# A change to a kernel

A Trainium2 kernel in raw Bass. Each change is traced through the code before it is run; then its result is given, and at the end why.

## The inputs

From the reference program:

~~~python
D_MODEL = 2048
BATCH = 1
SEQ = 256
DEPTH = 2
MEM_LEN = 256
N_EVEN = (DEPTH + 1) // 2
N_ODD = DEPTH // 2
WIDTH_A = D_MODEL // 2
WIDTH_B = D_MODEL // 2
POOL_WINDOWS = (2, 4, 8, 16)
N_POOL_GROUPS = len(POOL_WINDOWS)
POOL_GROUP = WIDTH_A // N_POOL_GROUPS
HGRN_HEAD_DIM = 128
HGRN_HEADS = WIDTH_B // HGRN_HEAD_DIM
HGRN_CHUNK = 32
SB_HEAD_DIM = 128
SB_HEADS = D_MODEL // SB_HEAD_DIM
SB_BLOCK = 128
XA_HEADS = 4
XA_HEAD_DIM = D_MODEL // XA_HEADS
EVEN_IN = 2 * WIDTH_A + 4 * WIDTH_B
ODD_IN = 4 * D_MODEL
EPS = 1e-6
kernel_name = 'hybrid_pool_hgrn2_stickbreak_block'
_drawn_inputs = setup_inputs
def setup_inputs(seed: int = 0) -> dict:
    key = jax.random.key(seed)
    ks = jax.random.split(key, 20)
    f32 = jnp.float32
    nrm = lambda k, shape, s: jax.random.normal(k, shape, f32) * s
    return {
        'x': nrm(ks[0], (BATCH, SEQ, D_MODEL), 1.0),
        'mem': nrm(ks[1], (BATCH, MEM_LEN, D_MODEL), 1.0),
        'norm_mix_g': 1.0 + nrm(ks[2], (DEPTH, D_MODEL), 0.02),
        'norm_xa_g': 1.0 + nrm(ks[3], (DEPTH, D_MODEL), 0.02),
        'norm_mem_g': 1.0 + nrm(ks[4], (DEPTH, D_MODEL), 0.02),
        'final_norm_g': 1.0 + nrm(ks[5], (D_MODEL,), 0.02),
        'w_in_even': nrm(ks[6], (N_EVEN, D_MODEL, EVEN_IN), D_MODEL ** -0.5),
        'pool_w': nrm(ks[7], (N_EVEN, N_POOL_GROUPS, POOL_GROUP, POOL_GROUP), POOL_GROUP ** -0.5),
        'pool_scale': 1.0 + nrm(ks[8], (N_EVEN, WIDTH_A), 0.02),
        'hgrn_lower_bounds': nrm(ks[9], (N_EVEN + 1, WIDTH_B), 0.1),
        'hgrn_norm_g': 1.0 + nrm(ks[10], (N_EVEN, WIDTH_B), 0.02),
        'w_out_even': nrm(ks[11], (N_EVEN, WIDTH_A + WIDTH_B, D_MODEL), (WIDTH_A + WIDTH_B) ** -0.5),
        'w_in_odd': nrm(ks[12], (N_ODD, D_MODEL, ODD_IN), D_MODEL ** -0.5),
        'w_out_odd': nrm(ks[13], (N_ODD, D_MODEL, D_MODEL), D_MODEL ** -0.5),
        'xa_wq': nrm(ks[14], (DEPTH, D_MODEL, D_MODEL), D_MODEL ** -0.5),
        'xa_wkv': nrm(ks[15], (DEPTH, D_MODEL, 2 * D_MODEL), D_MODEL ** -0.5),
        'xa_wo': nrm(ks[16], (DEPTH, D_MODEL, D_MODEL), D_MODEL ** -0.5),
    }
def setup_inputs(seed=0):
    import zlib
    import numpy as np
    out = dict(_drawn_inputs(seed))
    spreads = {}
    factors = {'norm_xa_g': 8.0,
     'norm_mem_g': 8.0,
     'final_norm_g': 2.742,
     'pool_scale': 8.0,
     'hgrn_norm_g': 7.436}
    for name, (base, spread) in spreads.items():
        noise = np.random.default_rng([zlib.crc32(name.encode()), seed]).standard_normal(out[name].shape)
        drawn = base * np.exp(spread * noise) if base else spread * noise
        out[name] = __import__('jax').numpy.asarray(drawn.astype(out[name].dtype))
    for name, factor in factors.items():
        out[name] = (out[name] * factor).astype(out[name].dtype)
    return out
~~~

## The kernel

This version passes the check below. Parts that the changes do not touch are left out, as marked.

~~~python
from contextlib import ExitStack
import concourse.bass as bass
from concourse import mybir
ALU = mybir.AluOpType
ACT = mybir.ActivationFunctionType
AX = mybir.AxisListType
F32 = mybir.dt.float32
F32R = mybir.dt.float32r
P = 128
D = 2048
S = 256
KT = D // P
CH = 256
NP = 4
KP = KT // NP
EPS = 1e-6
HC = 32
NHC = S // HC
HEAD = 128
XA_HEADS = 4
# ... lines 21 to 37 left out
C_KV0, C_POOL, C_GATE, C_HGRN, C_OUT0, C_XQ0, C_OX0 = 0, 16, 20, 24, 40, 48, 56
C_KV1, C_SB, C_OUT1, C_XQ1, C_OX1, C_END = 64, 80, 112, 120, 128, 136
def build(nc, x, mem, params, consts, inv_count, final_gain, pool_w, w_in_even, w_out_even, w_in_odd, w_out_odd,
          xa_wq, xa_wkv, xa_wo, out, stop=None):
    with ExitStack() as ctx:
# ... lines 43 to 49 left out
        ypair = sb("ypair", [P, KT, 2, S], F32R)
        xT = sb("xT", [P, KT, S])
        xkT = sb("xkT", [P, KT, S])
# ... lines 53 to 58 left out
        tmp = sb("tmp", [P, 2, 2, S])
        mrs = sb("mrs", [P, S + 2])
# ... lines 61 to 63 left out
        xq_qp = xq_v.rearrange("p m h n -> p (m h n)").rearrange("p (k h n) -> p k h n", k=4, h=2)
        SCR = 8192
        scratch = sb("scratch", [P, SCR])
        ps = ctx.enter_context(nc.psum_tensor("ps", [P, 8, 512], F32))
# ... lines 68 to 73 left out
        def view(off, *shape):
# ... lines 75 to 78 left out
            v = scratch[:, off:off + n]
            if len(shape) == 2:
                v = v.rearrange("p (a b) -> p a b", a=shape[0])
            if len(shape) == 3:
# ... lines 83 to 88 stand in the diff
        rs_col2 = rs_col.unsqueeze(2).to_broadcast([P, 2, S])
        mrs_row2 = mrs[:, 0:S].unsqueeze(1).to_broadcast([P, 2, S])
        eps = small[:, 10:11]
        xa_negmax, xa_sum, xa_rsum = small[:, 4:6], small[:, 6:8], small[:, 8:10]
        lb, oml = small[:, 16:24], small[:, 24:32]
        lb_t0, lb_t1 = small[:, 32:40], small[:, 40:48]
        in_sq = scratch[:, 0:NP * KP * S].rearrange("p (q n) -> p q n", q=NP)
# ... lines 96 to 98 left out
        hg_ke, hg_eb, hg_kt = view(2048, 2, S), view(2560, 2, S), view(3072, 2, S)
        hg_q, hg_ken, hg_i = view(3584, 2, S), view(4096, 4, P), view(4608, 2, S)
        hg_sc, hg_o, hg_sq = view(4096, 4, P), view(5120, 2, S), view(5632, 4, P)
# ... lines 102 to 107 stand in the diff
        xq_q, xq_e = view(0, 4, S), view(1024, 2, S)
        sb_q, sb_k, sb_v, sb_sg = view(0, 2, S), view(512, 2, S), view(1024, 2, S), view(1536, 2, S)
        sb_l, sb_sp, sb_a = view(2048, 2, 3 * P), view(2816, 2, 3 * P), view(3584, 2, 3 * P)
        sb_rc, sb_at = view(4352, 2, 3 * P), view(5120, 2, 3 * P)
        par_in, const_in, x_in, pool_in, out_done = (sem(n) for n in ("par_in", "const_in", "x_in", "pool_in", "out_done"))
        mem_in = [sem(f"mem_in{p}") for p in range(NP)]
        raw_in = [sem(f"raw_in{p}") for p in range(NP)]
        head_mem = [sem(f"head_mem{g}") for g in range(len(GROUPS))]
        head_w = [[sem(f"head_w{g}{j}") for j in range(2)] for g in range(len(GROUPS))]
        hi_ready = sem("hi_ready")
        lo_ready = sem("lo_ready")
        piece_done = sem("piece_done")
# ... lines 120 to 127 stand in the diff
            xa_q xa_qhi xa_qlo xa_khi xa_klo xa_vhi xa_vlo xa_ptlo xa_scores xa_max xa_exp xa_rs xa_p xa_ptr xa_pt xa_pv xa_hi
            sb_qr sb_kr sb_z sb_abs sb_exp sb_ln sb_sp0 sb_sp1 sb_cum sb_log sb_tr sb_at sb_aexp sb_am sb_vr sb_av sb_gate sb_gsig sb_gg sb_y
            cs_zero row_done fin_gain fin_sq fin_part fin_mean fin_root fin_rs""".split()
        s = {n: sem(n) for n in names}
        fin_out = [[sem(f"fin_out{half}{r}") for r in range(2)] for half in range(2)]
        def head_slot(g, j):
            a, b = GROUPS[g]
            w = (2 * (a // KP) + j) % NP
# ... lines 136 to 144 left out
        W_q, W_kv, W_o = ([wview(w[l]) for l in range(2)] for w in (xa_wq, xa_wkv, xa_wo))
        @block.sync
        def _(sp):
            def load_chunk(c, w, col):
                for p in range(NP):
                    sp.wait_ge(lo_ready, c * 4 + (p + 1))
                    sp.dma_start(raw[:, p], w[:, KP * p:KP * (p + 1), bass.ds(col, CH)]).then_inc(raw_in[p], 16)
            def plain(c0, w, n_chunks, first=0):
# ... lines 153 to 166 stand in the diff
                sp.wait_ge(lo_ready, c * 4 + (p + 1))
                sp.dma_start(raw[:, p], w[:, KP * p:KP * (p + 1), col:col + CH]).then_inc(raw_in[p], 16)
            for g, (a, b) in enumerate(GROUPS):
                if g >= 3:
                    sp.dma_start(xkT[:, a:b, :], mem[:, a:b, :]).then_inc(head_mem[g], 16)
                for j in range(2):
                    if a >= 2 * KP:
# ... lines 174 to 188 stand in the diff
            plain(C_POOL, W_ine, 8)
            with sp.Fori(0, 4, 1) as it:
                for j, base in enumerate((3, 4, 2, 5)):
                    load_chunk(it * 4 + (C_HGRN + j), W_ine, it * CH + base * WIDTH)
            plain(C_OUT0, W_oute, 8)
            plain(C_XQ0, W_q[0], 8)
            plain(C_OX0, W_o[0], 8)
# ... lines 196 to 203 stand in the diff
            plain(C_OUT1, W_outo, 8)
            plain(C_XQ1, W_q[1], 8)
            sp.wait_ge(s["sb_tr"], 16)
            sp.dma_start(fin_gain, final_gain).then_inc(s["fin_gain"], 16)
            wide(C_OX1, W_o[1], 0)
            for r in range(2):
                for half in (1, 0):
                    cols = slice(half * D // 2, (half + 1) * D // 2)
                    sp.wait_ge(fin_out[half][r], 2)
                    sp.dma_start(out[0, r * P:(r + 1) * P, cols], xv[:, r, cols]).then_inc(out_done, 16)
            sp.wait_ge(out_done, 64)
        @block.tensor
        def _(pe):
            mm, tr = nc.tensor.matmul, nc.tensor.transpose
            def piece(c, parity, p, operand, mode, ready=None, evacuated=1):
                if p == 0:
                    pe.wait_ge(evac_done, c + evacuated)
                pe.wait_ge(lo_ready, c * 4 + (p + 5))
                if ready is not None:
                    pe.wait_ge(ready[0], ready[1] + 2 * (p + 1))
# ... lines 224 to 231 left out
                last.then_inc(piece_done, 1)
            def chunk(c, parity, operand, mode, ready=None, hooks=(), evacuated=1):
                for p in range(NP):
                    piece(c, parity, p, operand, mode, ready, evacuated)
                    for at, work in hooks:
                        if at == p:
                            work()
            def stats(n, columns=False):
                pe.wait_ge(s["acc_ready"], n)
                if n > 1:
                    pe.wait_ge(s["rs_raw"], n - 1)
                bank = ps[:, 7, :]
                last = mm(bank[:, 0:S], ones, acc[:, 0, :], start=True, stop=not columns, skip_group_check=True)
                for r in range(2 if columns else 0):
# ... lines 246 to 263 stand in the diff
                        for r in range(2):
                            last = mm(ps[:, 2 * (e % 2) + r, :].rearrange("p (b n) -> p b n", b=2),
                                      ypair[:, k, x_part, r * P:(r + 1) * P],
                                      wpair[:, KP * p + 2 * a:KP * p + 2 * a + 2, w_part, :],
                                      start=(k == 0 and x_part == w_part), stop=(k == KT - 1 and x_part == 1))
                last.then_inc(piece_done, 1)
# ... lines 270 to 284 left out
            def last_stage(c0, ready):
                hooks = attend_hooks(XA_HEADS, XA_HEADS - 1, at=0)
# ... lines 287 to 313 left out
            def out_stage(c0, ready, heads=None, hooks=()):
                if heads is not None:
                    hooks = attend_hooks(heads, XA_HEADS - 1, at=0)
# ... lines 317 to 329 left out
            def attend_hooks(base, h, at):
                n = h + (base + 1)
                def scores():
                    pe.wait_ge(s["xa_klo"], n)
                    pe.wait_ge(ypair_ready, h * 2 + (40 if base else 16))
                    for half in range(2):
                        pe.wait_ge(s["xa_qlo"], n * 2 + (half - 1))
# ... lines 337 to 344 stand in the diff
                def turn():
                    pe.wait_ge(s["xa_p"], n)
                    for m in range(2):
# ... lines 348 to 370 left out
            pe.wait_ge(s["zero_ready"], 1)
            for n in range(10):
                mm(ps[:, 7, 0:P], sq[:, 0, 0:P], sq[:, 0, 0:P], start=True, stop=True, skip_group_check=True)
            for g, (a, b) in enumerate(GROUPS):
                for j in range(2):
                    w, kk = head_slot(g, j)
                    if head_ends(g):
                        pe.wait_ge(ypair_ready, 2 * (a // KP + 1))
                        pe.wait_ge(lo_ready, 2 * (a // KP) + j + 5)
                    else:
                        pe.wait_ge(s["mem_lo"], head_parts(g, 0) // 2 + 1)
                        pe.wait_ge(s["lo_part"], head_parts(g, j))
                    for k in range(a, b):
                        for t in range(2):
                            mm(ps[:, 2 * j + t, :], wpair[:, KP * w + k % KP, 0, t * P:(t + 1) * P],
                               ypair[:, k].rearrange("p h n -> p (h n)"), start=(k == 0), stop=False)
                        for t in range(2):
                            last = mm(ps[:, 2 * j + t, S:2 * S], wpair[:, KP * w + k % KP, 1, t * P:(t + 1) * P],
                                      ypair[:, k, 0], start=False, stop=(k == KT - 1))
                    if head_ends(g):
                        last.then_inc(piece_done, 1)
            chunk(2, 0, ypair, "T", hooks=((1, lambda: (
# ... lines 393 to 399 stand in the diff
                else:
                    chunk(c, c % 2, xpair, "T")
            def pool_product(g):
                def work():
                    pe.wait_ge(pool_in, 32)
                    pe.wait_ge(s["mixed_ready"], g + 1)
                    if g >= 2:
                        pe.wait_ge(s["pool_y"], 2 * (g - 1))
                    for b in range(2):
                        for t in range(2):
                            last = mm(ps[:, 4 + g % 2, b * S:(b + 1) * S], pool_wt[:, g, t, b * P:(b + 1) * P],
                                      pool_u[:, 2 * g + t, :], start=(t == 0), stop=(t == 1), skip_group_check=True)
                    last.then_inc(s["pool_mm"], 1)
# ... lines 413 to 445 left out
            def hgrn_tail(it, at, turn_at):
                def outputs():
# ... lines 448 to 453 left out
                    for h in range(2):
                        for n in range(1, NHC):
                            a, band = 2 * h + n // 4, (n % 4) * HC
# ... lines 457 to 466 left out
            hgrn(0, False)
            with pe.Fori(1, 4, 1) as it:
                hgrn(it, True)
# ... lines 470 to 478 stand in the diff
                    for h in range(2):
                        mm(ps[:, 4 + h, 0:P], sb_q[:, h, 0:P], sb_k[:, h, 0:P],
                           start=True, stop=False, skip_group_check=True)
                        mm(ps[:, 4 + h, P:3 * P], sb_q[:, h, P:S], sb_k[:, h, :],
# ... lines 483 to 508 left out
        def _(act):
            fn = nc.scalar.activation
# ... lines 511 to 514 left out
            def slot(c, steps=(), convert=True, swapped=False):
                for p in range(NP):
                    if convert:
                        split_hi(c + 1, p, 1 if swapped and p == NP - 1 else 0)
                    for at, work in steps:
                        if at == p:
                            work()
            def rs_root(n, dst=rs, width=S + 2):
# ... lines 523 to 531 left out
            def out_stage(c0, heads=None, pair=True, steps=(), after=None):
                def hi(it, j):
                    def work():
                        act.wait_ge(s["xg_ready"], n_xg + it * 2 + (j + 1))
                        k = it * 4 + 2 * j
                        fn(xpair[:, bass.ds(k, 2), 0, :], out_xg, ACT.Copy).then_inc(s["xg_hi"], 1)
# ... lines 538 to 551 left out
            def attend(base, h, at):
# ... lines 553 to 559 left out
                def values_hi():
                    act.wait_ge(s["xa_pv"], (n - 1) * 2)
                    fn(xq_v[:, :, 0], xv[:, :, bass.ds(h * 512, 512)], ACT.Copy).then_inc(s["xa_vhi"], 1)
                def copy_pt():
                    act.wait_ge(s["xa_ptr"], n)
                    fn(xq_pt[:, :, 0], ps[:, 5, :].rearrange("p (a b) -> p a b", a=2), ACT.Copy).then_inc(s["xa_pt"], 1)
                def hi():
                    for b in range(2):
                        act.wait_ge(s["xa_pv"], n * 2 + (b - 1))
                        fn(ypair[:, bass.ds(h * 4 + 2 * b, 2), 0, :],
                           ps[:, 6 + b, :].rearrange("p (a b) -> p a b", a=2), ACT.Copy).then_inc(s["xa_hi"], 1)
                return ((at, exps), (at, values_hi), (at + 1, copy_pt), (at + 2, hi))
# ... lines 572 to 578 stand in the diff
                slot(c0 + 1, ((2, keys_hi(base, 0)),))
                with act.Fori(1, XA_HEADS, 1) as it:
                    slot(it * 2 + c0, attend(base, it - 1, at=1))
                    slot(it * 2 + (c0 + 1), ((2, keys_hi(base, it)),))
            for g in range(3):
                at = slice(*GROUPS[g])
                act.dma_start(xkT[:, at, :], mem[:, at, :]).then_inc(head_mem[g], 16)
                if g == 0:
                    act.dma_start(par[:], params).then_inc(par_in, 16)
            act.wait_ge(s["eps_ready"], 1)
            fn(xa_sum[:, 0:1], eps, ACT.Copy)
            act.wait_ge(par_in, 16)
            for g, (a, b) in enumerate(GROUPS):
                act.wait_ge(head_mem[g], 16)
                for k in range(a, b):
                    fn(ypair[:, k, 0, :], xkT[:, k, :], ACT.Copy, scale=prm("mem0", k, 1)).then_inc(s["mem_hi"], 1)
                for j in range(2):
                    act.wait_ge(head_w[g][j], 16)
                    act.wait_ge(piece_done, 2 * (a // KP) + j + 1)
                    w, kk = head_slot(g, j)
                    fn(wpair[:, KP * w + kk.start:KP * w + kk.stop, 0, :], raw[:, w, kk], ACT.Copy).then_inc(
# ... lines 600 to 610 left out
            def x_hi(p):
                def work():
                    act.wait_ge(x_in, 64)
                    features_hi(xpair, xT, "mix0", p)
                return work
            def x_squares(p):
                def work():
                    act.wait_ge(s["acc_ready"], 1)
                    squares(xT, p)
# ... lines 620 to 639 left out
            def hgrn(it, pipelined):
# ... lines 641 to 657 left out
                def gate():
                    act.wait_ge(s["hg_gate"], it + 1)
                    fn(hg_sg, tmp[:, 1], ACT.Sigmoid).then_inc(s["hg_gsig"], 1)
# ... lines 661 to 665 left out
            def hgrn_tail(it, at, turn_at):
                def output_squares():
# ... lines 668 to 673 left out
                    fn(hg_rs, hg_ss, ACT.Ln, scale=1.0 / HEAD, bias=eps).then_inc(s["hg_r0"], 1)
                    act.wait_ge(s["hg_r0"], it + 1)
                    fn(hg_rs, hg_rs, ACT.Exp, scale=-0.5).then_inc(s["hg_r1"], 1)
                def output_hi():
                    act.wait_ge(s["hg_y1"], it + 1)
                    fn(ypair[:, bass.ds(it * 2 + 8, 2), 0, :], hg_o, ACT.Copy).then_inc(s["y_hi"], 1)
                return ((at, output_squares), (turn_at, output_hi))
            hgrn(0, False)
# ... lines 682 to 687 stand in the diff
                    act.wait_ge(mem_in[p], 16)
                    act.wait_ge(piece_done, (C_OX0 + 8) * 4 + (p + 1))
                    features_hi(ypair, xkT, "mem1", p)
                return work
            out_stage(C_OX0, heads=0, after=tuple((p, mem1_hi(p)) for p in range(NP)))
            slot(C_KV1)
            slot(C_KV1 + 1, ((2, lambda: rs_root(4)),))
# ... lines 695 to 697 left out
            with act.Fori(0, 8, 1) as it:
                def softplus():
                    nc.scalar.preload_act_table_set("natural_log_exp_and_others")
                    for h in range(2):
                        act.wait_ge(s["sb_z"], it * 2 + (h + 1))
                        fn(sb_l[:, h, :], ps[:, 4 + h, 0:3 * P], ACT.Abs).then_inc(s["sb_abs"], 1)
                    for h in range(2):
                        act.wait_ge(s["sb_abs"], it * 2 + (h + 1))
                        fn(sb_l[:, h, :], sb_l[:, h, :], ACT.Exp, scale=-1.0).then_inc(s["sb_exp"], 1)
                    for h in range(2):
                        act.wait_ge(s["sb_exp"], it * 2 + (h + 1))
                        fn(sb_l[:, h, :], sb_l[:, h, :], ACT.Ln, bias=1.0).then_inc(s["sb_ln"], 1)
                def weights():
                    for h in range(2):
                        act.wait_ge(s["sb_log"], it * 2 + (h + 1))
                        fn(sb_a[:, h, :], sb_rc[:, h, :], ACT.Exp).then_inc(s["sb_aexp"], 1)
                def turned():
                    for h in range(2):
                        act.wait_ge(s["sb_tr"], it * 2 + (h + 1))
                        fn(sb_at[:, h, :], ps[:, 4 + h, 0:3 * P], ACT.Copy).then_inc(s["sb_at"], 1)
                def gate():
                    act.wait_ge(s["sb_gate"], it + 1)
                    fn(sb_sg, tmp[:, 1], ACT.Sigmoid).then_inc(s["sb_gsig"], 1)
                    act.wait_ge(s["sb_y"], it + 1)
                    fn(ypair[:, bass.ds(it * 2, 2), 0, :], tmp[:, 1], ACT.Copy).then_inc(s["y_hi"], 1)
                c = it * 4 + C_SB
                slot(c)
                slot(c + 1)
# ... lines 726 to 731 stand in the diff
                    act.wait_ge(s["fin_sq"], 2 * e)
                fn(fin_junk[:, r], ps[:, 2 * (e % 2) + r, :], ACT.Square,
                   accum_out=fin_ss[:, r, e:e + 1]).then_inc(s["fin_sq"], 1)
            def block_squares(e):
                act.wait_ge(piece_done, (C_OX1 + 2 * e + 1) * 4 + 8)
# ... lines 737 to 746 left out
            for r in range(2):
# ... lines 748 to 750 left out
                fn(fin_mean[:, r:r + 1], fin_mean[:, r:r + 1], ACT.Sqrt).then_inc(s["fin_root"], 1)
# ... lines 752 to 756 left out
        def _(dve):
            v = nc.vector
            END = "end"
# ... lines 760 to 764 left out
            def slot(c, steps=(), convert=True):
                for p in range(NP):
                    for at, work in steps:
                        if at == END and p == NP - 1:
                            work()
                    if convert:
                        split_lo(c + 1, p)
                    for at, work in steps:
                        if at == p:
                            work()
            def take(c, parity, dst):
                dve.wait_ge(piece_done, c * 4 + 8)
                v.tensor_reduce(dst, ps[:, 2 * parity:2 * parity + 2, :].rearrange("p j (h n) -> p j n h", h=2),
                                AX.X, ALU.add).then_inc(evac_done, 1)
                dve.wait_ge(evac_done, c + 3)
            def rs_step(n, dst=rs, columns=True):
                dve.wait_ge(s["stats_done"], n)
                width = S + 2 if columns else S
                v.tensor_scalar(dst[:, 0:width], ps[:, 7, 0:width], 1.0 / D, EPS, ALU.mult, ALU.add).then_inc(s["rs_raw"], 1)
                dve.wait_ge(s["rs_root"], n)
                v.reciprocal(dst[:, 0:width], dst[:, 0:width]).then_inc(s["rs_ready"], 1)
                dve.wait_ge(s["rs_ready"], n)
            def features_lo(dst, src, gain, p, hi0, done):
                dve.wait_ge(s["in_hi"], hi0 + p + 1)
# ... lines 789 to 792 left out
            def add_squares(n, p):
                dve.wait_ge(s["in_sq"], n * NP + p + 1)
                v.tensor_tensor(in_sq[:, 0, :], in_sq[:, 0, :], in_sq[:, p, :], ALU.add).then_inc(s["in_added"], 1)
                dve.wait_ge(s["in_added"], n * NP + p)
            def fold_squares(n):
                v.tensor_tensor(in_sq[:, 0, 0:2 * S], in_sq[:, 0, 0:2 * S], in_sq[:, 0, 2 * S:4 * S],
# ... lines 799 to 814 stand in the diff
                        dve.wait_ge(piece_done, (c + 1) * 4 + 8)
                        for r in range(2):
                            v.tensor_scalar(xv[:, r, e * 2 * CH:(e + 1) * 2 * CH], ps[:, 2 * (e % 2) + r, :],
                                            mrs[:, S + r:S + r + 1], None, ALU.mult).then_inc(evac_done, 1)
                    slot(c)
                    slot(c + 1, ((END, values),))
# ... lines 821 to 848 left out
            def xq_stage(c0, base, n_stats):
                def query(it, j):
                    def work():
                        take(it * 2 + (c0 + j), j, tmp[:, j])
                        v.scalar_tensor_tensor(xq_q[:, 2 * j:2 * j + 2, :], tmp[:, j], XA_SCALE, rs_row2,
                                               ALU.mult, ALU.mult).then_inc(s["xa_q"], 1)
                        if j == 1:
                            split_query(it, 1)()
                    return work
                def split_query(it, j):
                    def work():
                        n = (it + base) * 2 + (j + 1)
                        pair = xq_qp[:, 2 * j:2 * j + 2]
                        dve.wait_ge(s["xa_q"], n)
                        dve.wait_ge(s["xa_pv"], (it + base) * 2)
                        v.tensor_copy(pair[:, :, 0, :], xq_q[:, 2 * j:2 * j + 2, :]).then_inc(s["xa_qhi"], 1)
                        dve.wait_ge(s["xa_qhi"], n)
                        v.tensor_tensor(pair[:, :, 1, :], xq_q[:, 2 * j:2 * j + 2, :], pair[:, :, 0, :].bitcast(F32),
                                        ALU.subtract).then_inc(s["xa_qlo"], 1)
                    return work
                slot(c0, ((3, lambda: rs_step(n_stats, columns=False)), (3, query(0, 0))))
                slot(c0 + 1, ((0, split_query(0, 0)), (2, keys_lo(base, 0)), (END, query(0, 1))))
                with dve.Fori(1, XA_HEADS, 1) as it:
                    slot(it * 2 + c0, attend(base, it - 1, at=1) + ((END, query(it, 0)),))
                    slot(it * 2 + (c0 + 1), ((0, split_query(it, 0)), (2, keys_lo(base, it)), (END, query(it, 1))))
# ... lines 874 to 881 stand in the diff
                n0 = out_count[0]
                out_count[0] += 8
                def residual(it, j, later=0):
                    def add_product():
                        c = it * 2 + (c0 + j)
                        blk = bass.ds(it * 4 + 2 * j, 2)
                        both = ps[:, 2 * j:2 * j + 2, :].rearrange("p j (h n) -> p j h n", h=2)
                        dve.wait_ge(piece_done, c * 4 + (8 + later))
                        v.tensor_tensor(xT[:, blk, :], both[:, :, 0], xT[:, blk, :], ALU.add).then_inc(s["x_half"], 1)
                        dve.wait_ge(s["x_half"], n0 + it * 2 + (j + 1))
                        v.tensor_tensor(xT[:, blk, :], both[:, :, 1], xT[:, blk, :], ALU.add).then_inc(evac_done, 1)
                    def lo():
                        dve.wait_ge(s["xg_hi"], n0 + it * 2 + (j + 1))
                        v.tensor_tensor(xpair[:, bass.ds(it * 4 + 2 * j, 2), 1, :], out_xg,
                                        xpair[:, bass.ds(it * 4 + 2 * j, 2), 0, :].bitcast(F32),
                                        ALU.subtract).then_inc(xpair_ready, 1)
# ... lines 898 to 913 left out
            for g, (a, b) in enumerate(GROUPS):
# ... lines 915 to 919 left out
                if head_ends(g):
                    last.then_inc(ypair_ready, 2)
                else:
                    last.then_inc(s["mem_lo"], 1)
                for j in range(2):
                    if head_ends(g):
                        dve.wait_ge(hi_ready, 2 * (a // KP) + j + 1)
                    else:
                        dve.wait_ge(s["hi_part"], head_parts(g, j))
                    w, kk = head_slot(g, j)
                    at = slice(KP * w + kk.start, KP * w + kk.stop)
                    v.tensor_tensor(wpair[:, at, 1, :], raw[:, w, kk], wpair[:, at, 0, :].bitcast(F32),
                                    ALU.subtract).then_inc(lo_ready if head_ends(g) else s["lo_part"], 1)
            def x_lo(p):
                return lambda: features_lo(xpair, xT, "mix0", p, 0, xpair_ready)
            def sums(n):
                return tuple((p, lambda p=p: add_squares(n, p)) for p in range(1, NP)) + ((3, lambda: fold_squares(n)),)
            def first_take(j):
                dve.wait_ge(piece_done, 11 + j)
# ... lines 939 to 945 stand in the diff
            add_squares(0, 3)
            fold_squares(0)
            first_take(0)
            split_lo(2, 1)
            first_take(1)
            split_lo(2, 2)
# ... lines 952 to 968 stand in the diff
            v.reciprocal(lb_t1, lb_t1).then_inc(s["lb_c"], 1)
# ... lines 970 to 976 stand in the diff
                    take(c, c % 2, tmp[:, c % 2])
                    v.tensor_tensor(pool_u[:, b:b + 2, :], tmp[:, c % 2], rs_row2, ALU.mult).then_inc(s["prod_ready"], 1)
                    dve.wait_ge(s["prod_ready"], c - C_POOL + 1)
# ... lines 980 to 984 left out
                    last.then_inc(s["cs_ready"], 1)
# ... lines 986 to 989 left out
            for g in range(4):
                def pool_gate():
                    t = tmp[:, g % 2]
                    take(C_GATE + g, g % 2, t)
                    v.tensor_tensor(t, t, rs_row2, ALU.mult).then_inc(s["pool_g"], 1)
                def pool_output():
                    t = tmp[:, g % 2]
                    dve.wait_ge(s["pool_sig_ready"], g + 1)
                    v.tensor_tensor(t, t, pool_sig, ALU.mult).then_inc(s["pool_gs"], 1)
# ... lines 999 to 1008 left out
            def hgrn(it, pipelined):
# ... lines 1010 to 1032 left out
                def keys():
                    dve.wait_ge(s["hg_kexp"], it + 1)
                    dve.wait_ge(s["hg_exps"], it + 1)
                    v.tensor_tensor(hg_kt, hg_kt, hg_k, ALU.mult)
                    v.tensor_tensor(hg_ke, hg_ke, hg_k, ALU.mult).then_inc(s["hg_keys"], 1)
# ... lines 1038 to 1055 left out
                    v.tensor_tensor(hg_q, tmp[:, 0], rs_row2, ALU.mult).then_inc(s["prod_ready"], 1)
# ... lines 1057 to 1069 left out
            def hgrn_tail(it, at, turn_at):
# ... lines 1071 to 1074 left out
                def finish():
# ... lines 1076 to 1080 left out
                    v.tensor_tensor(ypair[:, bass.ds(it * 2 + 8, 2), 1, :], hg_o,
                                    ypair[:, bass.ds(it * 2 + 8, 2), 0, :].bitcast(F32), ALU.subtract).then_inc(ypair_ready, 1)
                return ((at, scale), (turn_at, finish))
            hgrn(0, False)
            with dve.Fori(1, 4, 1) as it:
                hgrn(it, True)
            out_stage(C_OUT0, steps=hgrn_tail(3, 0, 1))
            xq_stage(C_XQ0, 0, 3)
# ... lines 1089 to 1097 stand in the diff
                    take(c, 0, tmp[:, 0])
                    v.scalar_tensor_tensor(sb_q, tmp[:, 0], SB_SCALE, rs_row2, ALU.mult, ALU.mult).then_inc(s["sb_qr"], 1)
                def keys():
                    take(c + 1, 1, tmp[:, 1])
                    v.tensor_tensor(sb_k, tmp[:, 1], rs_row2, ALU.mult).then_inc(s["sb_kr"], 1)
                def softplus():
                    for h in range(2):
                        dve.wait_ge(s["sb_ln"], it * 2 + (h + 1))
                        v.scalar_tensor_tensor(sb_sp[:, h, :], ps[:, 4 + h, 0:3 * P], 0.0, sb_l[:, h, :],
                                               ALU.max, ALU.add).then_inc(s["sb_sp0"], 1)
# ... lines 1108 to 1210 left out
                g.tensor_tensor(acc[:, 0, :], acc[:, 0, :], acc[:, 1, :], ALU.add).then_inc(s["acc_ready"], 1)
# ... lines 1212 to 1219 left out
                g.tensor_tensor(sq[:], cs[:, :, PAD:], cs[:, :, PAD - w:PAD - w + S], ALU.subtract).then_inc(s["diff_ready"], 1)
                pool.wait_ge(s["diff_ready"], n + 1)
                g.tensor_tensor(sq[:], sq[:], pool_inv[:, n, :].unsqueeze(1).to_broadcast([P, 2, S]), ALU.mult).then_inc(s["diff_scaled"], 1)
                pool.wait_ge(s["diff_scaled"], n + 1)
                g.tensor_tensor(u, sq[:], u, ALU.subtract).then_inc(s["mixed_ready"], 1)
# ... lines 1225 to 1250 left out
def kernel(**inputs):
# ... lines 1252 to 1256 left out
    def columns(v):
# ... lines 1258 to 1280 left out
~~~

## The check

Each version is built for the chip and then run in the instruction-level simulator with its race detector on. The run must end, and the outputs must be finite and agree with the reference within bounds. A version can fail by a data race, a semaphore race, a deadlock, NaN or inf, wrong values, a read of memory that it has not written, or a refusal by the build. The simulator fills memory that was never written with NaN and refuses most reads of bytes that still belong to an earlier tile.

## Change 1, to the kernel above

~~~diff
--- before.py
+++ after.py
@@ -83,6 +83,12 @@
                 v = v.rearrange("p (a b c) -> p a b c", a=shape[0], b=shape[1])
             return v
         ident, ones = const("ident"), const("ones")
+        def in_rows(ap):
+            return ap.rearrange("p (a r t) -> p r a t", a=4, r=2)
+        def head_keys(h):
+            return xkT[:, bass.ds(h * 4, 4), :].rearrange("p k n -> p (k n)").rearrange("p (a k n) -> p k a n", a=4, k=4)
+        def spread(ap):
+            return ap.rearrange("p k (a n) -> p k a n", a=4)
         rs_row = rs[:, 0:S]
         rs_row2 = rs_row.unsqueeze(1).to_broadcast([P, 2, S])
         rs_col = rs[:, S:S + 2]
@@ -102,6 +108,7 @@
         hg_on, hg_ss, hg_rs = view(5120, 4, P), small[:, 32:36], small[:, 36:40]
         hg_st = view(6144, 2, NHC - 1, P)
         out_xg = view(7168, 2, S)
+        key_turned = scratch[:, 7168:8192]
         fin_gain = scratch[:, 2048:2048 + D]
         fin_ss, fin_part, fin_mean = view(4096, 2, 4), scratch[:, 4104:4106], scratch[:, 4106:4108]
         fin_rs, fin_junk = scratch[:, 4108:4110], view(4608, 2, 512)
@@ -120,8 +127,8 @@
         evac_done = sem("evac_done")
         xpair_ready = sem("xpair_ready")
         ypair_ready = sem("ypair_ready")
-        names = """mem_hi mem_lo hi_part lo_part in_sq in_added in_hi zero_ready xt_done eps_ready acc_ready acc_zero stats_done rs_raw rs_root rs_ready mem_keys
-            lb_a lb_b lb_c lb_d lb_ready prod_ready cs_ready diff_ready diff_scaled mixed_ready pool_g pool_sig_ready pool_gs pool_mm pool_y
+        names = """key_ready keys_in mem_hi mem_lo hi_part lo_part in_sq in_added in_hi zero_ready xt_done eps_ready acc_ready acc_zero stats_done rs_raw rs_root rs_ready mem_keys
+            lb_a lb_b lb_c lb_d prod_ready cs_ready diff_ready diff_scaled mixed_ready pool_g pool_sig_ready pool_gs pool_mm pool_y
             y_hi hg_logit hg_sig hg_f0 hg_f1 hg_logf hg_bcum hg_exps hg_d hg_kexp hg_keys hg_ktr hg_kcopy hg_values
             hg_u hg_state hg_query hg_scores hg_scores_m hg_omm hg_osq hg_otr hg_r0 hg_r1 hg_gate hg_gsig hg_gg0 hg_gg1 hg_y0 hg_y1
             x_half x_sq xg_ready xg_hi
@@ -153,14 +160,25 @@
                 with sp.Fori(first, n_chunks // 2, 1) as it:
                     for j in range(2):
                         load_chunk(it * 2 + (c0 + j), w, it * (2 * CH) + j * CH)
-            def wide(c0, w, col):
-                for e in range(4):
+            def wide(c0, w, col, blocks=range(4), after=None):
+                for e in blocks:
                     for half in range(2):
                         for p in range(NP):
                             c, k = c0 + 2 * e + half, 8 * half + 2 * p
                             sp.wait_ge(lo_ready, c * 4 + (p + 1))
                             sp.dma_start(raw[:, p].rearrange("p (a b) n -> p a (b n)", a=2),
                                          w[:, k:k + 2, col + e * 2 * CH:col + (e + 1) * 2 * CH]).then_inc(raw_in[p], 16)
+                            if after is not None:
+                                after(e, 4 * half + p)
+            def move_keys(e, n, i):
+                sp.wait_ge(s["key_ready"], 2 * n)
+                band, quarter = slice(32 * (i % 4), 32 * (i % 4) + 32), slice(256 * (i // 4), 256 * (i // 4) + 256)
+                keys = xkT[:, 4 * e:4 * e + 4, :].rearrange("p k n -> p (k n)")
+                sp.dma_start(keys[band, quarter], key_turned[32 * (i // 4):32 * (i // 4) + 32,
+                                                             256 * (i % 4):256 * (i % 4) + 256]).then_inc(s["keys_in"], 16)
+            def move_block(e, n, i):
+                for j in range(2):
+                    move_keys(e, n, 2 * i + j)
             def load_memory(p):
                 sp.dma_start(xkT[:, KP * p:KP * (p + 1), :], mem[:, KP * p:KP * (p + 1), :]).then_inc(mem_in[p], 16)
             def load_piece(c, p, w, col):
@@ -174,15 +192,17 @@
                         sp.wait_ge(lo_ready, 2 * (a // KP) + j + 1)
                     w, kk = head_slot(g, j)
                     sp.dma_start(raw[:, w, kk], W_kv[0][:, a:b, j * CH:(j + 1) * CH]).then_inc(head_w[g][j], 16)
-            for c in range(2, 8):
+            for c in range(2, 4):
                 for p in range(NP):
                     load_piece(c, p, W_kv[0], c * CH)
                     if c == 2 and p == 1:
                         sp.dma_start(cst[:], consts).then_inc(const_in, 16)
-                    if c in (4, 5) and p % 2:
-                        q = 2 * (c - 4) + p // 2
-                        sp.dma_start(xT[:, KP * q:KP * (q + 1), :], x[:, KP * q:KP * (q + 1), :]).then_inc(x_in, 16)
-            wide(C_KV0 + 8, W_kv[0], D)
+            def load_x(e, i):
+                if e == 2 and i % 2:
+                    q = i // 2
+                    sp.dma_start(xT[:, KP * q:KP * (q + 1), :], x[:, KP * q:KP * (q + 1), :]).then_inc(x_in, 16)
+            wide(C_KV0, W_kv[0], 0, range(2, 4), after=load_x)
+            wide(C_KV0 + 8, W_kv[0], D, after=lambda e, i: move_block(2 + e, 1 + e, i) if e < 2 else None)
             sp.wait_ge(s["acc_ready"], 2)
             sp.dma_start(pool_inv, inv_count).then_inc(pool_in, 16)
             sp.dma_start(pool_wt, pool_w[0].rearrange("g (t p) d -> p (g t) d", p=P)).then_inc(pool_in, 16)
@@ -196,8 +216,8 @@
             sp.wait_ge(s["xa_scores"], XA_HEADS)
             for p in range(NP):
                 load_memory(p)
-            plain(C_KV1, W_kv[1], 8)
-            wide(C_KV1 + 8, W_kv[1], D)
+            wide(C_KV1, W_kv[1], 0, after=lambda e, i: move_block(e - 2, e + 1, i) if e > 1 else None)
+            wide(C_KV1 + 8, W_kv[1], D, after=lambda e, i: move_block(e + 2, e + 5, i) if e < 2 else None)
             with sp.Fori(0, 8, 1) as it:
                 for j in range(4):
                     load_chunk(it * 4 + (C_SB + j), W_ino, it * CH + j * D)
@@ -246,18 +266,22 @@
                     last = mm(bank[:, S + r:S + r + 1], acc[:, 0, r * P:(r + 1) * P], ones[:, 0:1],
                               start=False, stop=(r == 1), skip_group_check=True)
                 last.then_inc(s["stats_done"], 1)
-            def kv(c0, first=0, ready=None):
-                with pe.Fori(first, 4, 1) as it:
-                    for j in range(2):
-                        chunk(it * 2 + (c0 + j), j, ypair, "T", ready if j == 0 else None)
+            def kv_block(c, e, evacuated, ready=None, hooks=()):
+                for half in range(2):
+                    for p in range(NP):
+                        if half == p == 0:
+                            pe.wait_ge(evac_done, evacuated)
+                        pe.wait_ge(lo_ready, (c + half) * 4 + (p + 5))
+                        if ready is not None:
+                            pe.wait_ge(ypair_ready, ready + 2 * ((4 * half + p) // 2 + 1))
+                        wide_piece(e, half, p)
+                        for at, work in hooks:
+                            if at == 4 * half + p:
+                                work()
+            def kv_values(c0):
                 for e in range(4):
-                    for half in range(2):
-                        for p in range(NP):
-                            wide_piece(c0 + 8 + 2 * e + half, e, half, p)
-            def wide_piece(c, e, half, p):
-                if half == p == 0:
-                    pe.wait_ge(evac_done, c + 1 if e == 0 else c)
-                pe.wait_ge(lo_ready, c * 4 + (p + 5))
+                    kv_block(c0 + 2 * e, e, c0 + 2 * e)
+            def wide_piece(e, half, p):
                 for a in range(2):
                     k = 8 * half + 2 * p + a
                     for x_part, w_part in ((0, 0), (0, 1), (1, 0)):
@@ -337,8 +361,9 @@
                         for r in range(2):
                             for k in range(2 * half, 2 * half + 2):
                                 for q_part, k_part in ((0, 0), (0, 1), (1, 0)):
-                                    last = mm(ps[:, 4, r * S:(r + 1) * S], xq_qp[:, k, q_part, r * P:(r + 1) * P],
-                                              ypair[:, bass.ds(h * 4 + k, 1), k_part, :].rearrange("p a n -> p (a n)"),
+                                    last = mm(ps[:, 4, r * S:(r + 1) * S].rearrange("p (m a t) -> p m a t", m=2, a=4),
+                                              xq_qp[:, k, q_part, r * P:(r + 1) * P],
+                                              in_rows(ypair[:, bass.ds(h * 4 + k, 1), k_part, :].rearrange("p a n -> p (a n)")),
                                               start=(r == k == 0 and q_part == k_part),
                                               stop=(k == 3 and q_part == 1), skip_group_check=True)
                     last.then_inc(s["xa_scores"], 1)
@@ -393,7 +418,9 @@
                 pe.wait_ge(const_in, 16),
                 stats(1, columns=True))),))
             chunk(3, 1, ypair, "T")
-            kv(C_KV0, first=2)
+            for e in range(2, 4):
+                kv_block(2 * e, e, 2 * e + (e == 2))
+            kv_values(C_KV0 + 8)
             for c in range(C_POOL, C_GATE):
                 if c == C_POOL:
                     chunk(c, 0, xpair, "T", (xpair_ready, 0), ((3, lambda: stats(2, columns=True)),), evacuated=0)
@@ -470,9 +497,10 @@
             out_stage(C_OUT0, (ypair_ready, 8), hooks=hgrn_tail(3, 0, 1))
             xq_stage(C_XQ0, 0, (xpair_ready, 8), 3)
             out_stage(C_OX0, (ypair_ready, 16), heads=0)
-            chunk(C_KV1, 0, ypair, "T", (ypair_ready, 24))
-            chunk(C_KV1 + 1, 1, ypair, "T", hooks=((2, lambda: stats(4, columns=True)),))
-            kv(C_KV1, first=1)
+            kv_block(C_KV1, 0, C_KV1 + 1, ready=24, hooks=((6, lambda: stats(4, columns=True)),))
+            for e in range(1, 4):
+                kv_block(C_KV1 + 2 * e, e, C_KV1 + 2 * e)
+            kv_values(C_KV1 + 8)
             with pe.Fori(0, 8, 1) as it:
                 def logits():
                     pe.wait_ge(s["sb_kr"], it + 1)
@@ -572,7 +600,7 @@
             def keys_hi(base, h):
                 def work():
                     act.wait_ge(s["xa_scores"], h + base)
-                    fn(ypair[:, bass.ds(h * 4, 4), 0, :], xkT[:, bass.ds(h * 4, 4), :], ACT.Copy).then_inc(s["xa_khi"], 1)
+                    fn(spread(ypair[:, bass.ds(h * 4, 4), 0, :]), head_keys(h), ACT.Copy).then_inc(s["xa_khi"], 1)
                 return work
             def xq_stage(c0, base, n_stats):
                 slot(c0, ((3, lambda: rs_root(n_stats, width=S)),))
@@ -682,6 +710,7 @@
             with act.Fori(1, 4, 1) as it:
                 hgrn(it, True)
             out_stage(C_OUT0, steps=hgrn_tail(3, 0, 1))
+            act.wait_ge(s["keys_in"], 2 * 256)
             xq_stage(C_XQ0, 0, 3)
             def mem1_hi(p):
                 def work():
@@ -726,6 +755,7 @@
                 slot(c + 2, ((1, softplus),))
                 slot(c + 3, ((0, weights), (2, turned), (3, gate)))
             out_stage(C_OUT1)
+            act.wait_ge(s["keys_in"], 6 * 256)
             xq_stage(C_XQ1, XA_HEADS, 5)
             def row_squares(e, r):
                 if e:
@@ -799,16 +829,32 @@
                                 ALU.add).then_inc(s["in_added"], 1)
                 dve.wait_ge(s["in_added"], n * NP + NP)
                 v.tensor_tensor(acc[:, 0, :], in_sq[:, 0, 0:S], in_sq[:, 0, S:2 * S], ALU.add).then_inc(s["acc_ready"], 1)
-            def keys(c0, it, j):
+            def scale_keys(j):
+                for k in range(2):
+                    out = head_keys(j // 2)[:, 2 * (j % 2) + k].rearrange("p a (r t) -> p r a t", r=2)
+                    last = v.tensor_tensor(out, tmp[:, j % 2, k].rearrange("p (r a t) -> p r a t", r=2, a=4),
+                                           mrs[:, 0:S].rearrange("p (r a t) -> p r a t", r=2, a=4), ALU.mult)
+                last.then_inc(s["mem_keys"], 1)
+            def keys(j):
                 def work():
-                    take(it * 2 + (c0 + j), j, tmp[:, j])
-                    v.tensor_tensor(xkT[:, bass.ds(it * 4 + 2 * j, 2), :], tmp[:, j], mrs_row2, ALU.mult).then_inc(s["mem_keys"], 1)
+                    take(j, j % 2, tmp[:, j % 2])
+                    scale_keys(j)
                 return work
-            def kv(c0, first):
-                if first < 4:
-                    with dve.Fori(first, 4, 1) as it:
-                        for j in range(2):
-                            slot(it * 2 + (c0 + j), ((END, keys(c0, it, j)),))
+            def key_block(c, e, n):
+                def work():
+                    got = tmp.rearrange("p a b n -> p (a b n)").rearrange("p (r f) -> p r f", r=2)
+                    dve.wait_ge(piece_done, (c + 1) * 4 + 8)
+                    for r in range(2):
+                        v.tensor_scalar(got[:, r, :], ps[:, 2 * (e % 2) + r, :], mrs[:, S + r:S + r + 1], None,
+                                        ALU.mult).then_inc(evac_done, 1)
+                    if n > 1:
+                        dve.wait_ge(s["keys_in"], 256 * (n - 1))
+                    for r in range(2):
+                        dve.wait_ge(evac_done, c + 3 + r)
+                        v.transpose(key_turned.rearrange("p (b k r t) -> p r k b t", b=4, k=4, r=2)[:, r],
+                                    got[:, r, :].rearrange("p (k b t) -> p k b t", k=4, b=4)).then_inc(s["key_ready"], 1)
+                return work
+            def kv(c0):
                 for e in range(4):
                     c = c0 + 8 + 2 * e
                     def values(e=e, c=c):
@@ -874,8 +920,8 @@
             def keys_lo(base, h):
                 def work():
                     dve.wait_ge(s["xa_khi"], h + (base + 1))
-                    v.tensor_tensor(ypair[:, bass.ds(h * 4, 4), 1, :], xkT[:, bass.ds(h * 4, 4), :],
-                                    ypair[:, bass.ds(h * 4, 4), 0, :].bitcast(F32), ALU.subtract).then_inc(s["xa_klo"], 1)
+                    v.tensor_tensor(spread(ypair[:, bass.ds(h * 4, 4), 1, :]), head_keys(h),
+                                    spread(ypair[:, bass.ds(h * 4, 4), 0, :].bitcast(F32)), ALU.subtract).then_inc(s["xa_klo"], 1)
                 return work
             out_count = [0]
             def out_stage(c0, heads=None, pair=True, steps=(), after=None):
@@ -939,7 +985,7 @@
                 v.tensor_reduce(tmp[:, j], ps[:, 2 * j:2 * j + 2, :].rearrange("p j (h n) -> p j n h", h=2),
                                 AX.X, ALU.add).then_inc(evac_done, 1)
             def first_keys(j):
-                v.tensor_tensor(xkT[:, 2 * j:2 * j + 2, :], tmp[:, j], mrs_row2, ALU.mult).then_inc(s["mem_keys"], 1)
+                scale_keys(j)
             add_squares(0, 1)
             add_squares(0, 2)
             split_lo(2, 0)
@@ -952,17 +998,17 @@
             split_lo(2, 3)
             dve.wait_ge(evac_done, 4)
             slot(2, ((1, lambda: rs_step(1, mrs)), (1, lambda: first_keys(0)), (2, lambda: first_keys(1)),
-                     (END, lambda: dve.wait_ge(s["mem_keys"], 2)), (END, keys(0, 1, 0))))
-            slot(3, ((END, keys(0, 1, 1)),))
-            slot(4, ((END, keys(0, 2, 0)),))
-            slot(5, ((END, keys(0, 2, 1)),))
-            slot(6, tuple((p, x_lo(p)) for p in range(NP)) + ((END, keys(0, 3, 0)),))
-            slot(7, sums(1) + ((END, keys(0, 3, 1)),))
+                     (END, lambda: dve.wait_ge(s["mem_keys"], 2)), (END, keys(2))))
+            slot(3, ((END, keys(3)),))
+            slot(4)
+            slot(5, ((END, lambda: dve.wait_ge(s["mem_keys"], 4)), (END, key_block(4, 2, 1))))
+            slot(6, tuple((p, x_lo(p)) for p in range(NP)))
+            slot(7, sums(1) + ((END, lambda: dve.wait_ge(s["key_ready"], 2)), (END, key_block(6, 3, 2))))
             v.tensor_tensor(lb, prm("bound0"), prm("bound1"), ALU.max).then_inc(s["lb_a"], 1)
             dve.wait_ge(s["lb_a"], 1)
             v.tensor_tensor(lb_t0, prm("bound0"), lb, ALU.subtract)
             v.tensor_tensor(lb_t1, prm("bound1"), lb, ALU.subtract).then_inc(s["lb_a"], 1)
-            kv(C_KV0, first=4)
+            kv(C_KV0)
             dve.wait_ge(s["lb_b"], 1)
             v.tensor_tensor(lb_t1, lb_t0, lb_t1, ALU.add).then_inc(s["lb_c"], 1)
             dve.wait_ge(s["lb_c"], 1)
@@ -970,7 +1016,7 @@
             dve.wait_ge(s["lb_c"], 2)
             v.tensor_tensor(lb, lb_t0, lb_t1, ALU.mult).then_inc(s["lb_d"], 1)
             dve.wait_ge(s["lb_d"], 1)
-            v.tensor_scalar(oml, lb, -1.0, 1.0, ALU.mult, ALU.add).then_inc(s["lb_ready"], 1)
+            v.tensor_scalar(oml, lb, -1.0, 1.0, ALU.mult, ALU.add)
             for c in range(C_POOL, C_GATE):
                 def pool_input():
                     b = 2 * (c - C_POOL)
@@ -1089,9 +1135,14 @@
             def mem1_lo(p):
                 return lambda: features_lo(ypair, xkT, "mem1", p, 4, ypair_ready)
             out_stage(C_OX0, heads=0, after=tuple((p if p < NP - 1 else END, mem1_lo(p)) for p in range(NP)))
-            slot(C_KV1, ((END, keys(C_KV1, 0, 0)),))
-            slot(C_KV1 + 1, ((2, lambda: rs_step(4)), (END, keys(C_KV1, 0, 1))))
-            kv(C_KV1, first=1)
+            slot(C_KV1)
+            slot(C_KV1 + 1, ((2, lambda: rs_step(4)), (END, key_block(C_KV1, 0, 3))))
+            for e in range(1, 4):
+                def turned(e=e):
+                    dve.wait_ge(s["key_ready"], 4 + 2 * e)
+                slot(C_KV1 + 2 * e)
+                slot(C_KV1 + 2 * e + 1, ((END, turned), (END, key_block(C_KV1 + 2 * e, e, 3 + e))))
+            kv(C_KV1)
             with dve.Fori(0, 8, 1) as it:
                 c = it * 4 + C_SB
                 def queries():
~~~

### Trace

1. Hunks in order.
- Views: `in_rows`, `head_keys`, `spread`, over `xkT`/`ypair`, key index order (a r t).
- `key_turned = scratch[:, 7168:8192]`, over `out_xg` and part of `hg_st`.
- Names: `key_ready`, `keys_in` added, `lb_ready` dropped.
- SP: `wide` gains `blocks` and `after`. `move_keys`/`move_block` are SBUF-to-SBUF DMAs raising `keys_in`. Layer 0 loads chunks 2–3 plain, 4–7 wide, with `x` loads riding along. Layer 1 loads all key chunks wide.
- PE: `kv_block`, `kv_values`, `wide_piece` on banks 0–3; scores read permuted keys; the call sites change.
- ACT: `keys_hi` through the new views; two `keys_in` waits.
- DVE: `scale_keys`, `keys(j)`, `key_block`, `keys_lo`, slots 2–7, and `kv` reduced to values. The `lb_ready` increment goes, and layer 1 slots change.

2. Key layout. A `key_block` evacuates `got[:, r, f]`: token r·128+p, feature f=(k b t). `v.transpose` works on independent 32×32 blocks, as the Trainium skill's VectorE page states. Partition 32q+t of `key_turned` therefore holds at (b k r t') token r·128+32q+t', feature 128k+32b+t. `move_keys` i copies rows 32(i//4), columns 256(i%4) to band 32(i%4), quarter 256(i//4): q=i//4 becomes a, b=i%4 becomes the partition band. The moved row (k r t) has 4·2·32=256 elements. `head_keys` reads (a k n) with n=(r t), which agrees.

3. Direct path and scores. `scale_keys` writes `head_keys(j // 2)[:, 2 * (j % 2) + k]` as (a r t) from tokens (r a t), the same order. `keys_hi` copies to `ypair` as (a n), and `in_rows` turns it to r a t, matching the output `(m a t)`. Each bank-4 output still covers 256 columns. Values are right if these instructions run.

4. `mrs` in layer 1. `rs_step(4)` writes `rs`, while `key_block` reads `mrs[:, S + r:S + r + 1]`. Is that stale? The memory statistics come from `rs_step(1, mrs)` with columns, and layer 1's keys and values used `mrs` before too; `mem` is unchanged, so the scale is the intended one.

5. PSUM evacuation. `take(c)` waits `evac_done, c + 3`, so after chunk c the count is c+3. `key_block` raises it twice per two chunks and waits c+3 and c+4. PE block e=2 (c=4, banks 0,1) must follow chunk 2: count 5, and `2 * e + (e == 2)` gives 5. Block e=3 (c=6, banks 2,3) must follow chunk 3: count 6, given 6. Values at c=8 follow block 2: 8, given 8. Chunk 16 follows values through chunk 13: count 16, and `evacuated=0` gives 16. Layer 1: 65, 66, 68, 70, then 72, each equal to what the bank needs.

6. `piece_done`. `key_block(4, 2, 1)` waits (4+1)·4+8=28, which is chunk 5 complete. Its weights were split in slots 3 and 4, before slot 5's END. No cycle for the first block on that semaphore. It then waits `mem_keys, 4`; j=0..3 raise it once each, so 4 arrives.

7. `key_block` n=1 has no `keys_in` wait (`if n > 1`). Its two transposes raise `key_ready` to 2. SP `move_keys(2, 1, i)` waits `key_ready, 2`. Sixteen moves, i=0..15, each `then_inc(s["keys_in"], 16)`, make 256. n=2's moves wait `key_ready` 4, which comes only after DVE saw 256, so the counts of the two rounds do not mix.

8. When does SP issue those sixteen moves? They ride on `wide(C_KV0 + 8, W_kv[0], D, after=lambda e, i: move_block(2 + e, 1 + e, i) if e < 2 else None)`. In `wide`, for e=0, half 0 is chunk 8 (i=0..3) and half 1 is chunk 9 (i=4..7). Each trip runs `sp.wait_ge(lo_ready, c * 4 + (p + 1))`, then the load, then `after(e, 4 * half + p)`, which issues moves 2i and 2i+1.
- First trip, i=0: c=8, p=0, wait 33; moves 0, 1.
- Middle, i=4: c=9, p=0, wait 37; moves 8, 9.
- Last, i=7: c=9, p=3, wait 9·4+4=40; only then moves 14, 15.

9. What brings `lo_ready` to 40? PE needs `c * 4 + (p + 5)` for piece p of chunk c, so piece 3 of chunk 8 is number 32+3+5=40. The load of chunk 9 into `raw[:, 3]` therefore waits for `split_lo(8, 3)`, as a single `raw` slot per p requires. The body of `split_lo` is left out; the printed PE and SP counts fix its numbering.

10. Where does DVE run `split_lo(8, 3)`? In `slot(7, ...)`, with `split_lo(c + 1, p)`. The printed slot body first does `if at == END and p == NP - 1: work()` and only afterwards `split_lo(c + 1, p)`. So at p=3 the END steps come first: wait `key_ready, 2`, then `key_block(6, 3, 2)`. That work waits `piece_done` 36 (chunk 7, whose pieces were split in slot 6), evacuates, then executes `dve.wait_ge(s["keys_in"], 256 * (n - 1))`, which is 256.

11. Cycle test. At that wait DVE has split pieces 0..2 of chunk 8, so `lo_ready` is 39. SP has passed i=6 (wait 39) and issued moves 0..13: `keys_in` reaches 14·16=224. At i=7 SP waits for 40. DVE waits for 256, with the missing 32 in moves 14 and 15 behind that SP wait. Does another engine raise either count? `keys_in` is raised only in `move_keys`, on SP. The lo conversions shown are all on DVE's in-order stream. Neither can advance, and this holds on every schedule.

12. Could the ACT side free it? ACT's split_hi supplies raw-to-hi copies, not `lo_ready`; PE's chunk 8 piece 3 itself waits for 40. Nothing there helps.

13. Layer 1 repeats it. `key_block(66, 1, 4)` sits at END of slot 67 and waits 768. Moves of n=3 ride on `wide(C_KV1, ...)` with e=2, chunks 68 and 69. Its i=7 waits `lo_ready` 69·4+4=280, which is `split_lo(68, 3)`, again after the END work.

14. Remaining places. `key_turned` overlaps `hg_st` (6144–7936) and `out_xg`. In layer 0 the n=2 moves read it, and ACT's `keys_in, 2 * 256` comes only after the HGRN stage. Whether the `hg_st` writer is ordered after those DMA reads lies in omitted lines; it would matter only beyond slot 7. `oml` loses its increment; a reader waiting on `lb_ready` is not printed. The transpose views have at most three free dims, innermost 32 contiguous.

15. Weighing. The layout, bank counts and values agree. The wait in step 11 is certain and arrives in layer 0 before any HGRN write can race. The forecast is a deadlock: DVE at `keys_in` 256 (value 224), SP at `lo_ready` 40 (value 39), with PE and ACT starving behind them.

Verdict before the run: it deadlocks (chance of passing: 4 in 100).

### Result

The version deadlocked.

~~~text
DeadlockException: Deadlock detected!
simulate(): machine quiescent with 43 timeline(s) still parked — deadlock:
  core 0 I-11110: parked on SemWait { wait: SyncWait { sync_type: semaphore, id: 152, ant_name: Some("acc_ready"), wait_mode: sem_ge_imm, wait_value: Some(2), wait_reg: None }, receive_overhead_ns: 35 }
  core 0 I-170: parked on SemWait { wait: SyncWait { sync_type: semaphore, id: 135, ant_name: Some("lo_ready"), wait_mode: sem_ge_imm, wait_value: Some(40), wait_reg: None }, receive_overhead_ns: 0 }
  core 0 I-1954: parked on SemWait { wait: SyncWait { sync_type: semaphore, id: 135, ant_name: Some("lo_ready"), wait_mode: sem_ge_imm, wait_value: Some(40), wait_reg: None }, receive_overhead_ns: 29 }
[cut]
~~~

## Trying a fix

Steps 8 to 11 found it: the parked `lo_ready` 40 is chunk 9's last load, holding back moves 14 and 15 that `key_block` awaits. Moves must precede that wait; step 13's repeats share `wide`. For step 14's likely scratch reuse, SP also waits on `keys_in` in both layers.

~~~diff
--- before.py
+++ after.py
@@ -166,9 +166,9 @@
                         for p in range(NP):
                             c, k = c0 + 2 * e + half, 8 * half + 2 * p
+                            if after is not None:
+                                after(e, 4 * half + p)
                             sp.wait_ge(lo_ready, c * 4 + (p + 1))
                             sp.dma_start(raw[:, p].rearrange("p (a b) n -> p a (b n)", a=2),
                                          w[:, k:k + 2, col + e * 2 * CH:col + (e + 1) * 2 * CH]).then_inc(raw_in[p], 16)
-                            if after is not None:
-                                after(e, 4 * half + p)
             def move_keys(e, n, i):
                 sp.wait_ge(s["key_ready"], 2 * n)
@@ -204,4 +204,5 @@
             wide(C_KV0, W_kv[0], 0, range(2, 4), after=load_x)
             wide(C_KV0 + 8, W_kv[0], D, after=lambda e, i: move_block(2 + e, 1 + e, i) if e < 2 else None)
+            sp.wait_ge(s["keys_in"], 2 * 256)
             sp.wait_ge(s["acc_ready"], 2)
             sp.dma_start(pool_inv, inv_count).then_inc(pool_in, 16)
@@ -219,4 +220,5 @@
             wide(C_KV1, W_kv[1], 0, after=lambda e, i: move_block(e - 2, e + 1, i) if e > 1 else None)
             wide(C_KV1 + 8, W_kv[1], D, after=lambda e, i: move_block(e + 2, e + 5, i) if e < 2 else None)
+            sp.wait_ge(s["keys_in"], 6 * 256)
             with sp.Fori(0, 8, 1) as it:
                 for j in range(4):
~~~

All sixteen moves of a round are now issued once `lo_ready` is 39, so `keys_in` reaches 256, and likewise each later round. A round's first move waits for `key_ready` earlier, but the transposes that raise it do not need that load. The new SP waits put later scratch writers behind the moves through their weight loads. The remaining risk is a same-engine overwrite of `out_xg`, or a clash with an unprinted scratch view; passing is likelier than not. Chance of passing: 70 in 100.

The patched version passed the check.

The pass confirms that issuing each pair of moves before its load's wait ends the deadlock, and that layer 1 runs through. It proves no need for the two SP waits: the first rests on later writers of scratch such as that of `hg_st`, the second, after which no HGRN stage runs, on left-out writers of scratch such as that of `out_xg`. They hold SP's following loads until the moves land, and may be more order than needed. The interleaving stays. The patched version was not run on a chip.

## Why change 1 failed

The rule, from the in-order streams in the code: a wait cannot be met by work that is queued behind a later increment of the same engine.

Before the change, DVE's `keys` waited only for `piece_done` and `evac_done`, so no SP copy stood between it and the next `split_lo`.

A chip would hang too: the Trainium skill's hang page lists unsatisfiable semaphore waits as a cause (not run).

The trace in hindsight. The verdict before the run was right. One detail of step 6 is false: slot 5 lists the `mem_keys` 4 wait before `key_block(4, 2, 1)`, so it comes ahead of the `piece_done` 28 wait, not after it; the verdict does not rest on that order. Steps 8 to 11 decided it. The counts 39 and 224 are computed, not printed.

Step 9 inferred the numbering of `split_lo`, whose body is left out, from the PE and SP counts; the message supports it. Step 13's layer 1 cycle was not reached by the failing run and follows from the code; the patched version mends it in the same `wide`.

Step 14's doubt about `hg_st` over `key_turned` rests on omitted lines. The failing run stopped before it, and the patched version adds SP waits there, so neither run shows whether the unpatched order would race.

To carry over. When copies are interleaved into a load loop that is paced by a consumer's progress count, take the last copy's pacing value and check that the consumer reaches it before it waits for all the copies.
